# A change to a kernel

A Trainium2 kernel in raw Bass. Each change is traced through the code before it is run; then its result is given, and at the end why.

## The inputs

From the reference program:

~~~python
D_MODEL = 1024
BATCH = 1
SEQ = 512
DEPTH = 2
N_MIXERS = 2
NORM_EPS = 1e-6
MLA_HEADS = 8
MLA_Q_LORA = 384
MLA_KV_LORA = 256
MLA_NOPE = 128
MLA_ROPE = 64
MLA_V = 128
ROPE_THETA = 10000.0
ATTN_QBLOCK = 128
HG_HEADS = 8
HG_DK = D_MODEL // HG_HEADS
HG_DV = D_MODEL // HG_HEADS
HG_CHUNK = 64
PEER_HEADS = 8
PEER_NKEYS = 128
PEER_EXPERTS = PEER_NKEYS * PEER_NKEYS
PEER_QDIM = 256
PEER_HALF = PEER_QDIM // 2
PEER_TOPK = 16
PEER_TBLOCK = 128
kernel_name = 'hybrid_mla_hgrn2_peer'
_drawn_inputs = setup_inputs
def setup_inputs(seed: int = 0) -> dict:
    key = jax.random.key(seed)
    ks = jax.random.split(key, 20)
    n_a = (DEPTH + N_MIXERS - 1) // N_MIXERS
    n_b = DEPTH // N_MIXERS
    F = HG_HEADS * HG_DK
    E = HG_HEADS * HG_DV
    def nrm(k, shape, scale):
        return jax.random.normal(k, shape, jnp.float32) * scale
    def gain(k, shape):
        return 1.0 + 0.02 * jax.random.normal(k, shape, jnp.float32)
    return {
        'x': nrm(ks[0], (BATCH, SEQ, D_MODEL), 1.0),
        'positions': jnp.broadcast_to(jnp.arange(SEQ, dtype=jnp.int32), (BATCH, SEQ)),
        'ln_mix': gain(ks[1], (DEPTH, D_MODEL)),
        'ln_ffn': gain(ks[2], (DEPTH, D_MODEL)),
        'ln_final': gain(ks[3], (D_MODEL,)),
        'mla_w_in': nrm(ks[4], (n_a, D_MODEL, MLA_Q_LORA + MLA_KV_LORA + MLA_ROPE), D_MODEL ** -0.5),
        'mla_q_norm': gain(ks[5], (n_a, MLA_Q_LORA)),
        'mla_w_q_up': nrm(ks[6], (n_a, MLA_Q_LORA, MLA_HEADS * (MLA_NOPE + MLA_ROPE)), MLA_Q_LORA ** -0.5),
        'mla_kv_norm': gain(ks[7], (n_a, MLA_KV_LORA)),
        'mla_w_kv_up': nrm(ks[8], (n_a, MLA_KV_LORA, MLA_HEADS * (MLA_NOPE + MLA_V)), MLA_KV_LORA ** -0.5),
        'mla_w_out': nrm(ks[9], (n_a, MLA_HEADS * MLA_V, D_MODEL), (MLA_HEADS * MLA_V) ** -0.5),
        'hg_w_in': nrm(ks[10], (n_b, D_MODEL, 2 * F + 2 * E), D_MODEL ** -0.5),
        'hg_lb': nrm(ks[11], (DEPTH, F), 0.5),
        'hg_out_norm': gain(ks[12], (n_b, E)),
        'hg_w_out': nrm(ks[13], (n_b, E, D_MODEL), E ** -0.5),
        'peer_w_q': nrm(ks[14], (DEPTH, D_MODEL, PEER_HEADS * PEER_QDIM), D_MODEL ** -0.5),
        'peer_sub_keys': nrm(ks[15], (DEPTH, PEER_HEADS, 2, PEER_NKEYS, PEER_HALF), PEER_HALF ** -0.5),
        'peer_u': nrm(ks[16], (DEPTH, PEER_EXPERTS, D_MODEL), D_MODEL ** -0.5),
        'peer_v': nrm(ks[17], (DEPTH, PEER_EXPERTS, D_MODEL), (PEER_HEADS * PEER_TOPK) ** -0.5),
    }
def setup_inputs(seed=0):
    import zlib
    import numpy as np
    out = dict(_drawn_inputs(seed))
    spreads = {}
    factors = {'ln_mix': 3.158,
     'ln_ffn': 41.147,
     'ln_final': 9.027,
     'mla_q_norm': 8.0,
     'mla_kv_norm': 8.0,
     'hg_out_norm': 18.052}
    for name, (base, spread) in spreads.items():
        noise = np.random.default_rng([zlib.crc32(name.encode()), seed]).standard_normal(out[name].shape)
        drawn = base * np.exp(spread * noise) if base else spread * noise
        out[name] = __import__('jax').numpy.asarray(drawn.astype(out[name].dtype))
    for name, factor in factors.items():
        out[name] = (out[name] * factor).astype(out[name].dtype)
    return out
~~~

## The kernel

This version passes the check below. Parts that the changes do not touch are left out, as marked.

~~~python
from contextlib import ExitStack
import numpy as np
import concourse.bass as bass
from concourse import mybir
ALU = mybir.AluOpType
ACT = mybir.ActivationFunctionType
AX = mybir.AxisListType
F32 = mybir.dt.float32
F32R = mybir.dt.float32r
BF16 = mybir.dt.bfloat16
F16 = mybir.dt.float16
I32 = mybir.dt.int32
U32 = mybir.dt.uint32
P = 128
SEQ, DM = 512, 1024
TT = SEQ // P
KC = DM // P
HEADS = 8
EPS = 1e-6
Q_LORA, KV_LORA, NOPE, ROPE = 384, 256, 128, 64
QC, VC = Q_LORA // P, KV_LORA // P
Q_TILES = HEADS + HEADS * ROPE // P
PARTNER = [lane ^ 16 for lane in range(32)]
ATT_SCALE = float(NOPE + ROPE) ** -0.5
THETA = 10000.0
# ... lines 26 to 31 stand in the diff
SMALLEST_F = 2.0 ** -63
INV_2PI = 1.0 / (2.0 * np.pi)
ROUNDER = 12582912.0
TWO_PI = [6.28125, 0.0019350051879882812]
TWO_PI.append(2.0 * np.pi - TWO_PI[0] - TWO_PI[1])
PI_BELOW = 3.1415925
RING = 4
APART = 2
AFTER_VALUES = (TT - 1, *range(TT - 1))
GF = 4
GG = NKEYS // GF
DENSE_T = TT - 1
D = DENSE_T * P
FAR = TT - 1
QUADS = D // 4
HALF_QUADS = 8
HALF_TOK = 4 * HALF_QUADS
HALVES = QUADS // HALF_QUADS
ROWS = 6
EARLY_ROWS = 4
FIRST_GATHER = 12
FIRST_DVE_LOW = 36
ROUTES_AT = 38
FIRST_QUAD, END_QUAD = 41, 118
FAR_STEPS = NKEYS - 6
STREAM = [("z", 6), ("q_up", 5), ("k_up", 2), ("v_up", 2), ("mla_out", 8),
          ("pq0", 16), ("u0", NKEYS), ("v0", NKEYS),
          ("hg_q", 8), ("hg_f", 8), ("hg_i", 8), ("hg_g", 8), ("hg_out", 8),
          ("pq1", 16), ("u1", NKEYS), ("v1", NKEYS)]
BASE, N_TILES = {}, 0
for _name, _n in STREAM:
    BASE[_name] = N_TILES
    N_TILES += _n
C_ID, C_ONE, C_IOTA, C_CAUSAL, C_INV, C_SGN, C_COLS = 0, 128, 256, 384, 512, 513, 514
G_NAMES = [("mix0", KC), ("ffn0", KC), ("mix1", KC), ("ffn1", KC), ("q", QC), ("kv", VC), ("out", KC),
           ("lb0", KC), ("lb1", KC)]
G_AT, G_COLS = {}, 0
for _name, _n in G_NAMES:
    G_AT[_name] = G_COLS
    G_COLS += _n
ARENA = 26304
M_LEVEL, M_IOTA, M_PAIR, M_COLS = SEQ, SEQ + 8 * P, SEQ + 9 * P, SEQ + 9 * P + 2 * TOPK
GATE_UNIT = 4096.0
def quads_before(tile):
    return QUADS * min(max(tile - FIRST_QUAD, 0), END_QUAD - FIRST_QUAD) // (END_QUAD - FIRST_QUAD)
def dots_before(tile):
    first = FIRST_DVE_LOW - RING + 1
    return HK * min(max(tile - first, 0), NKEYS - first) // (NKEYS - first)
def dots_done_by(count):
    return next(t for t in range(NKEYS) if dots_before(t + 1) >= count)
def low_by_dve(n):
    return any(BASE[f"u{k}"] + FIRST_DVE_LOW <= n < BASE[f"v{k}"] + NKEYS for k in range(2))
def adds_before(step):
    return min(HK * step // FAR_STEPS, HK)
def lows_before(n):
    return sum(not low_by_dve(k) for k in range(n)), sum(low_by_dve(k) for k in range(n))
class Banks:
    def __init__(self):
        self.bank, self.before, self.ready, self.frees = {}, {}, {}, {}
        self.signals = 0
        self.count = {"act": 0, "dve": 0, "exp": 0, "state": 0, "kd": 0, "sum": 0, "spread": 0, "gate": 0}
        self.turn, self.last = {}, {}
    def add(self, key, frees, tile=None, banks=tuple(range(8))):
        n = self.turn.get(banks, 0)
        self.turn[banks] = n + 1
        bank = self.bank[key] = banks[n % len(banks)]
        self.before[key] = self.last.get(bank)
        self.last[bank] = key
        if tile is None:
            self.signals += 1
            self.ready[key] = ("ps_ready", self.signals)
        else:
            self.ready[key] = ("tile_used", tile + 1)
        self.count[frees] += 1
        self.frees[key] = (frees, self.count[frees])
SPREAD_AT = {(5, 6): 0, (6, 3): 1, (6, 6): 2, (7, 3): 3}
ROOTS = [(0, 4), (4, 7), (7, 8)]
def gate_parts(h, p):
    n = 8 * h + p
    return (2, 1, 2, 1, 1, 1, 0, 0)[(n - 4) % 8] if 4 <= n < 8 * HEADS - 4 else 0
def gate_finished(n):
    return n // 8 if n % 8 == 5 else None
def recurrence():
    part = 0
    while part < KC:
        yield "gate", 0, part
        part += 1
    for n in range(8 * HEADS + 2):
        h, p = divmod(n, 8)
        if n < 8 * HEADS:
            if p == 1:
                yield "kd", h, 0
            yield "a", h, p
            if p == 3:
                yield "st", h, 0
            if (h, p) in SPREAD_AT:
                yield "spread", SPREAD_AT[h, p], 0
            for k in range(gate_parts(h, p)):
                yield "gate", part // KC, part % KC
                part += 1
        if n >= 2 and (n - 2) % 8 == 7:
            yield "values", (n - 2) // 8, 0
            yield "ho", (n - 2) // 8, 0
        if n % 8 == 0 and n >= 16:
            yield "hss", n // 8 - 2, 0
    yield "spread", 4, 0
    yield "project", 0, 0
    yield "hss", HEADS - 1, 0
    yield "spread", 5, 0
    yield "spread", 6, 0
    yield "project", 2, 0
# ... lines 143 to 151 stand in the diff
    norm(0)
    for m in range(6):
        b.add(("z", m), "dve" if m == 5 else "act", BASE["z"] + m)
        if m in (3, 5):
            b.add(("zss", m // 5), "sum")
    for m in range(Q_TILES):
        end = 3 * m + 2
        last = end % 8 == 7 or m == Q_TILES - 1
        b.add(("q_up", m), "act" if m < HEADS else "dve", BASE["q_up"] + end // 8 if last else None)
    for m in range(8):
        end = 2 * m + 1
        b.add(("k_up", m), "act", BASE["k_up"] + end // 8 if end % 8 == 7 else None)
    for n in range(8):
        b.add(("v_up", n), "act", BASE["v_up"] + VC - 1 if n == 7 else None, (3, 4, 5, 6, 7))
        if n == 1:
            for k in range(AHEAD):
                b.add(("s", k), "exp", None, (0, 1, 2, 3))
    for n in range(AHEAD, 4 * HEADS + AHEAD + 1):
        if n < 4 * HEADS:
            b.add(("s", n), "exp", None, (0, 1, 2, 3))
        if AHEAD <= n < 4 * HEADS + AHEAD:
# ... lines 173 to 181 stand in the diff
            if n >= 1:
                b.add((f"sc{layer}", n - 1), "act")
        for n in range(2 * DENSE_T):
            b.add((f"v{layer}", n), "dve", BASE[f"v{layer}"] + NKEYS - 1 if n == 2 * DENSE_T - 1 else None,
                  (4, 5, 6, 7, 0, 1))
    peer(0)
    norm(2)
    for n in range(8):
        b.add(("hg_q", n), "act", BASE["hg_q"] + n)
    for n in range(8):
        b.add(("hg_f", n), "act", BASE["hg_f"] + n)
    eight("hg_i", BASE["hg_i"] + 7, "act", (2, 3, 6, 0, 1, 4, 5, 7))
    for what, h, p in recurrence():
        if what == "a":
            b.add(("a", h, p), "dve", None, (0, 1))
        elif what == "gate":
            if p == 0:
                b.add(("hg_g", h), "gate", BASE["hg_g"] + h, (6,))
        elif what not in ("values", "project"):
            b.add((what, h), *{"spread": ("spread", None, (4,)), "kd": ("kd", None, (4,)), "st": ("state", None, (5,)),
                               "ho": ("act", None, (7,)), "hss": ("sum", None, (5,))}[what])
    eight("hg_out", BASE["hg_out"] + 7, "dve", (0, 1, 2, 3, 6, 7, 5, 4))
    peer(1)
    return b
def model(nc, x, pos, consts, masks, gains, fgain, frows, mla_t, hg_t, pq_t, keys_t, u_t, u_rows, v_t, out):
    jobs = plan()
    ctx = ExitStack()
    with ctx:
        def sb(name, shape, dt=F32):
            return ctx.enter_context(nc.sbuf_tensor(name, shape, dt))
        sems = {}
        def sem(name):
            if name not in sems:
                sems[name] = ctx.enter_context(nc.semaphore(name))
            return sems[name]
        acts_dram = nc.dram_tensor("acts_dram", [NKEYS, P, D], F32, kind="Internal").ap()
        gates_dram = nc.dram_tensor("gates_dram", [GG, P, HALVES, GF, HALF_TOK], F32, kind="Internal").ap()
        PS = ctx.enter_context(nc.psum_tensor("PS", [P, 8, 512], F32))
        w_raw = sb("w_raw", [P, RING, 1024])
        w_hi = sb("w_hi", [P, RING, 1024], F32R)
        w_lo = sb("w_lo", [P, RING, 1024], F32R)
        x_hi = sb("x_hi", [P, KC, SEQ], F32R)
        x_lo = sb("x_lo", [P, KC, SEQ], F32R)
        resid = sb("resid", [P, TT, DM])
        const = sb("const", [P, C_COLS])
        mask_bits = sb("mask_bits", [P, M_COLS], mybir.dt.uint16)
        mask = mask_bits[:, :].bitcast(BF16)
        gain = sb("gain", [P, G_COLS])
        stat = sb("stat", [P, 16])
        arena = sb("arena", [P, ARENA])
        row_top, row_rec, row_bias, row_sum = (
            [stat[:, AHEAD * n + k:AHEAD * n + k + 1] for k in range(AHEAD)] for n in range(4))
        ident = const[:, C_ID:C_ID + P]
        ones = const[:, C_ONE:C_ONE + P]
        iota = const[:, C_IOTA:C_IOTA + P]
        causal = const[:, C_CAUSAL:C_CAUSAL + P]
        keep = mask[:, 0:SEQ]
        iota_pairs = mask[:, M_IOTA:M_PAIR].rearrange("p (e w) -> p e w", w=2)
        pair16 = mask[:, M_PAIR:M_COLS].rearrange("p (a w) -> p a w", w=2)
        level_mask = [mask[:, SEQ + P * n:SEQ + P * (n + 1)] for n in range(8)]
        def f32(ap):
            return ap.bitcast(F32)
        def cut(offset, *shape):
            n = int(np.prod(shape))
            ap = arena[:, offset:offset + n]
            if len(shape) == 1:
                return ap
            names = "abcd"[:len(shape)]
            return ap.rearrange(f"p ({' '.join(names)}) -> p {' '.join(names)}", **dict(zip(names, shape)))
        zT = cut(0, 5, SEQ)
        cosT, sinT = cut(3584, SEQ), cut(4096, SEQ)
        tmp = cut(4608, 4, SEQ)
        qn, kn = cut(6656, HEADS, SEQ), cut(10752, HEADS, SEQ)
        qr, kr = cut(14848, 4, SEQ), cut(16896, SEQ)
        vtok = cut(17408, TT, DM)
        pT = cut(21504, 2, TT, SEQ)
        prob = cut(0, AHEAD, SEQ)
        posi = tmp[:, 1, :].bitcast(I32)
        scaled = cut(22176, TT, DM)
        act_st = cut(0, RING, D)
# ... lines 262 to 321 left out
        def tile_order(k):
            return AFTER_VALUES if k in (2, 4) else tuple(range(TT))
# ... lines 324 to 332 left out
        def was_freed(eng, key):
            frees, count = jobs.frees[key]
            eng.wait_ge(freed[frees], count)
        def wait_low(eng, n):
            by_pool, by_dve = lows_before(n)
            if low_by_dve(n):
                eng.wait_ge(dve_low, by_dve + 1)
            else:
                eng.wait_ge(pool_low, by_pool + 1)
# ... lines 342 to 366 left out
        def _(sp):
# ... lines 368 to 371 left out
            def load_range(name, count, first=0):
                tiles = blocks[name]
                for k in range(first, first + count):
# ... lines 375 to 383 left out
            def experts(layer):
# ... lines 385 to 387 left out
                was_freed(sp, ("mla_out", 7) if layer == 0 else ("hg_out", 7))
# ... lines 389 to 440 left out
        def _(pool):
            def lows(first, end):
                for n in range(first, end):
# ... lines 444 to 446 left out
            def gather(layer, first, end):
                for k in range(first, end):
# ... lines 449 to 493 left out
        def _(act):
# ... lines 495 to 527 left out
            def norm(k, last_tile=None):
                rstd_of_resid(k)
                if k == 0:
                    for n in range(2):
                        high(n, n, 0)
                    act.wait_ge(sem("gain_in"), 16)
                else:
                    for n in range(last_tile - APART + 1, last_tile + 1):
                        next_high(n)
                for c in range(KC):
                    g = G_AT[["mix0", "ffn0", "mix1", "ffn1"][k]] + c
                    ready(act, ("xT", k, c))
                    act.activation(x_hi[:, c, :], PSb(("xT", k, c)), ACT.Copy,
                                   scale=gain[:, g:g + 1]).then_inc(sem("x_high"), 1)
# ... lines 542 to 544 left out
            norm(0)
# ... lines 546 to 626 left out
            for n in range(8 - APART):
                next_high(BASE["mla_out"] + n)
            def experts(layer):
# ... lines 630 to 633 left out
                norm(2 * layer + 1, bq - 1)
# ... lines 635 to 677 left out
                for s in range(2 * NKEYS):
# ... lines 679 to 685 left out
                    if s < 2 * NKEYS - APART:
# ... lines 687 to 697 left out
            norm(2, BASE["v0"] + NKEYS - 1)
# ... lines 699 to 723 left out
            def decay(h):
                act.wait_ge(sem("cumulated"), h + 1)
                if h >= 2:
                    was_freed(act, ("st", h - 2))
# ... lines 728 to 746 left out
            def roots(b):
                first, last = ROOTS[b]
                was_freed(act, ("hss", last - 1))
                act.activation(root_sq[:, first:last, :], mean_sq[:, first:last, :], ACT.Sqrt)\
# ... lines 751 to 765 left out
            was_freed(act, ("hg_i", 1))
# ... lines 767 to 805 left out
            for n in range(8 - APART):
# ... lines 807 to 810 left out
        def _(dve):
# ... lines 812 to 832 left out
            def norm(k, name=None, scale=scale_rows):
                for i in range(TT + 1):
                    if i == 1 and k in (2, 4):
                        scale(k, 0)
                    if i < TT and (i or k not in (2, 4)):
                        if name is not None:
                            add_to_resid(name, tile_order(k)[i])
                        if i >= 2 or i == 1 and k not in (2, 4):
                            scale(k, i - 1)
                        mean_square(k, i)
                    if i == TT:
                        scale(k, i - 1)
                if scale is not scale_rows:
                    return
                for c in range(KC):
                    g = G_AT[["mix0", "ffn0", "mix1", "ffn1"][k]] + c
                    dve.wait_ge(sem("x_high"), KC * k + c + 1)
                    free(dve.scalar_tensor_tensor(x_lo[:, c, :], PSb(("xT", k, c)), gain[:, g:g + 1],
                                                  f32(x_hi[:, c, :]), ALU.mult, ALU.subtract),
                         ("xT", k, c))
            def add_to_resid(name, t):
# ... lines 854 to 857 left out
                was_freed(dve, (name, 2 * t + 1))
                dve.sem_inc(sem("resid_done"), 1)
            dve.memset(stat[:, 12:13], 1.0).then_inc(sem("one_made"), 1)
            norm(0)
# ... lines 862 to 887 left out
            def latent_mean(n):
# ... lines 889 to 891 left out
                was_freed(dve, ("zss", n))
                dve.sem_inc(sem("latent_mean"), 1)
            def scale_latents(n, ms):
                dve.wait_ge(sem("latent_root"), n + 1)
                chain(dve.reciprocal(tmp[:, n, :], tmp[:, n, :]))
                for m in ms:
                    was_freed(dve, ("z", m))
# ... lines 899 to 916 left out
            was_freed(dve, ("q_up", Q_TILES - 1))
            dve.sem_inc(sem("rotated"), 1)
            def row_max(n):
# ... lines 920 to 922 left out
                if n >= AHEAD:
                    was_freed(dve, ("s", n - AHEAD))
# ... lines 925 to 937 left out
            for n in range(4 * HEADS):
                w = (n % 4 + 1) * P
                was_freed(dve, ("s", n))
# ... lines 941 to 1006 left out
            def experts(layer):
                bu, bv = BASE[f"u{layer}"], BASE[f"v{layer}"]
                norm(2 * layer + 1, "mla_out" if layer == 0 else "hg_out")
                dve.wait_ge(sem("far_gain_in"), 16 * (layer + 1))
                dve.tensor_tensor(far_x, scaled[:, FAR, :], far_gain, ALU.mult).then_inc(sem("far_scaled"), 1)
                for n in range(16):
                    was_freed(dve, (f"sc{layer}", n))
# ... lines 1014 to 1124 left out
            norm(2, "v0")
            out_gain = gain[:, G_AT["out"]:G_AT["out"] + HEADS]
            chain(dve.tensor_scalar(out_gain, out_gain, 0.5, None, ALU.mult))
            for h in range(HEADS):
                was_freed(dve, ("hg_f", h))
# ... lines 1130 to 1154 left out
            def mask_level(n):
# ... lines 1156 to 1164 left out
                was_freed(dve, ("a", h, p - 1))
# ... lines 1166 to 1183 left out
            def gate_head(h):
                was_freed(dve, ("ho", h))
                was_freed(dve, ("hg_g", h))
# ... lines 1187 to 1197 left out
            def head_rstd(b):
                first, last = ROOTS[b]
                dve.wait_ge(sem("head_root"), b + 1)
                dve.reciprocal(rstd[:, first:last, :], root_sq[:, first:last, :]).then_inc(sem("head_rstd"), 1)
            def gated(h):
# ... lines 1203 to 1205 left out
                was_freed(dve, ("spread", h))
# ... lines 1207 to 1211 left out
            for n in range(8 * HEADS):
                h, k = divmod(n, 8)
                scale_level(n)
                if n >= 2:
                    mask_level(n - 2)
                if k == 3 and h >= 2:
                    head_mean(h - 2)
                if gate_finished(n) is not None:
                    gate_silu(gate_finished(n))
                if k == 6:
                    dve.wait_ge(sem("decay"), h + 1)
                    states(h)
                if k == 7:
                    if h >= 1:
                        gate_head(h - 1)
                    dve.wait_ge(sem("level_x"), (h + 1) * LEVELS)
                    dve.tensor_tensor(gq[:, h, :], gq[:, h, :], e_all[:, h % 2, :], ALU.mult)\
                       .then_inc(sem("q_decayed"), 1)
                if (h, k) == (5, 5):
                    head_rstd(0)
                if (h, k) in ((6, 1), (6, 6), (7, 1), (7, 6)):
                    gated({(6, 1): 0, (6, 6): 1, (7, 1): 2, (7, 6): 3}[h, k])
                if (h, k) in ((7, 1), (7, 3), (7, 5)):
                    gated_low(k // 2)
            mask_level(8 * HEADS - 2)
            mask_level(8 * HEADS - 1)
            gated_low(3)
            head_mean(6)
            head_rstd(1)
            gated(4)
            gate_head(7)
            head_mean(7)
            gated(5)
            gated_low(4)
            head_rstd(2)
            gated(6)
            gated_low(5)
            gated(7)
            gated_low(6)
            gated_low(7)
            experts(1)
            dve.wait_ge(sem("product_made"), 2 * NKEYS)
            dve.sem_inc(sem("final_free"), 1)
            def scale_final(k, i):
                t = tile_order(k)[i]
                if i == 0:
                    dve.wait_ge(sem("fgain_in"), 16)
                reciprocal_root(k, i)
                dve.scalar_tensor_tensor(final[:, t, :], resid[:, t, :], stat[:, t:t + 1], final_gain,
                                         ALU.mult, ALU.mult).then_inc(sem("final_made"), 1)
            norm(4, "v1", scale_final)
        @block.tensor
        def _(pe):
            def begin(key):
                if jobs.before[key] is not None:
                    was_freed(pe, jobs.before[key])
            def end(mm, key):
                return mm.then_inc(sem(jobs.ready[key][0]), 1)
            def three(ps, wh, wl, xh, xl, start, stop):
                pe.matmul(ps, wh, xh, start=start, stop=False)
                pe.matmul(ps, wh, xl, start=False, stop=False)
                return pe.matmul(ps, wl, xh, start=False, stop=stop)
            def across(ps, slot, normed=None, first=0, last=KC):
                cols = ps.shape[-1]
                for kc in range(first, last):
                    if normed is not None:
                        was_freed(pe, ("xT", normed, kc))
                    w = slice(kc * P, (kc + 1) * P)
                    mm = three(ps, w_hi[:, slot, w], w_lo[:, slot, w], x_hi[:, kc, 0:cols], x_lo[:, kc, 0:cols],
                               kc == 0, kc == KC - 1)
                return mm
            def projection(name, m, normed=None):
                n = BASE[name] + m
                wait_low(pe, n)
                begin((name, m))
                end(across(PSb((name, m)), n % RING, normed if m == 0 else None), (name, m))
            def half_row(name, kcs, x_at, kc, n):
                slot, xc = (BASE[name] + kc) % RING, x_at + kc
                t, w = slice(n // 2 * P, n // 2 * P + P), slice(n % 2 * 512, n % 2 * 512 + 512)
                if kc == 0:
# ... lines 1292 to 1303 stand in the diff
                        if t == 0:
                            wait_low(pe, BASE[name] + kc)
                            x_wait(kc)
                        for n in (2 * t, 2 * t + 1):
                            mm = half_row(name, kcs, x_at, kc, n)
                            if kc == kcs - 1:
                                end(mm, (name, n))
                        if t == TT - 1 and kc < kcs - 1:
                            mm.then_inc(tile_used, 1)
            def norm(k):
                for i, t in enumerate(tile_order(k)):
                    pe.wait_ge(sem("scaled"), TT * k + i + 1)
                    for c in range(KC):
                        if i == 0:
                            begin(("xT", k, c))
                        mm = pe.transpose(PSb(("xT", k, c))[:, t * P:(t + 1) * P],
                                          scaled[:, t, c * P:(c + 1) * P], ident)
                        if i == TT - 1:
                            end(mm, ("xT", k, c))
            pe.wait_ge(sem("ident_in"), 16)
            norm(0)
            pe.wait_ge(sem("const_in"), 16)
            def sum_of_squares(n, ms):
                begin(("zss", n))
                for m in ms:
                    pe.wait_ge(sem("latent_sq"), m + 1)
                    mm = pe.matmul(PSb(("zss", n)), ones, qn[:, m, :], start=m == ms[0], stop=m == ms[-1])
                end(mm, ("zss", n))
            for k in range(4):
                projection("z", k, 0)
            sum_of_squares(0, range(QC))
            projection("z", 4)
            wait_low(pe, BASE["z"] + 5)
            begin(("z", 5))
            for kc in range(KC):
                mm = across(PSb(("z", 5)), (BASE["z"] + 5) % RING, None, kc, kc + 1)
                if kc < QC + VC:
                    mm.then_inc(sem("latent_room"), 1)
            end(mm, ("z", 5))
            sum_of_squares(1, range(QC, QC + VC))
            def blocks_of(name, count, kcs, x_at):
                for m in range(count):
                    begin((name, m))
                    for kc in range(kcs):
                        b = kcs * m + kc
                        n = BASE[name] + b // 8
                        w = slice(b % 8 * P, b % 8 * P + P)
                        if name == "q_up" and m == 0:
                            pe.wait_ge(sem("latent_low"), kc + 1)
                        if b % 8 == 0:
                            wait_low(pe, n)
                        mm = three(PSb((name, m)), w_hi[:, n % RING, w], w_lo[:, n % RING, w],
                                   x_hi[:, x_at + kc, :], x_lo[:, x_at + kc, :], kc == 0, kc == kcs - 1)
                        if b % 8 == 7 and kc < kcs - 1:
                            mm.then_inc(tile_used, 1)
                    end(mm, (name, m))
            blocks_of("q_up", Q_TILES, QC, 0)
            pe.wait_ge(sem("latent_low"), QC + VC)
            blocks_of("k_up", 8, VC, QC)
            def score(n):
                h, qt = n // 4, n % 4
                w, q, part = (qt + 1) * P, slice(qt * P, qt * P + P), slice(h % 2 * 64, h % 2 * 64 + 64)
                begin(("s", n))
                s = PSb(("s", n))[:, 0:w]
                pe.matmul(s, qn[:, h, q], kn[:, h, 0:w], start=True, stop=False)
                end(pe.matmul(s, qr[part, h // 2, q], kr[part, 0:w], start=False, stop=True), ("s", n))
            for t in range(TT):
                for kc in range(VC):
                    if t == 0:
                        wait_low(pe, BASE["v_up"] + kc)
                    for n in (2 * t, 2 * t + 1):
                        mm = half_row("v_up", VC, QC, kc, n)
                        if kc == VC - 1:
                            end(mm, ("v_up", n))
                    if t == TT - 1 and kc < VC - 1:
                        mm.then_inc(tile_used, 1)
                if t == 0:
                    pe.wait_ge(sem("rotated"), 1)
# ... lines 1382 to 1393 stand in the diff
                        mm = pe.transpose(PSb(("pT", k))[:, j * P:(j + 1) * P],
                                          prob[:, k % AHEAD, j * P:(j + 1) * P], ident)
                    end(mm, ("pT", k))
                if n > AHEAD and (n - AHEAD) % 4 == 0:
                    h = (n - AHEAD) // 4 - 1
# ... lines 1399 to 1410 stand in the diff
                    pe.sem_inc(gates_made, 4)
                norm(2 * layer + 1)
                for n in range(17):
                    if n < 16:
                        key = (f"pq{layer}", n)
                        wait_low(pe, bq + n)
                        begin(key)
                        end(across(PSb(key), (bq + n) % RING, 2 * layer + 1 if n == 0 else None), key)
                    if n >= 1:
                        key = (f"sc{layer}", n - 1)
                        begin(key)
                        if n == 1:
                            pe.wait_ge(sem("keys_in"), 16 * (layer + 1))
                        was_freed(pe, (f"pq{layer}", n - 1))
                        for t in range(TT):
                            mm = pe.matmul(PSb(key)[:, t * P:(t + 1) * P], qT[:, (n - 1) % 2, t * P:(t + 1) * P],
                                           keysT[:, n - 1, :], start=True, stop=True)
                        end(mm, key)
                was_freed(pe, (f"sc{layer}", 15))
                def route_rows():
                    for n in range(3):
                        pe.wait_ge(*((sem("routed"), layer + 1) if n < 2 else (sem("gates"), layer + 1)))
                        for t in range(DENSE_T):
                            src = ids[:, n, t, :] if n < 2 else top[:, t].rearrange("p h k -> p (h k)")
                            mm = pe.transpose(PS[:, 4 + n, t * P:(t + 1) * P], src, ident)
                        mm.then_inc(sem("routeT_ps"), 1)
                def spread(q):
                    pe.wait_ge(sem("routeT"), layer + 1)
                    pe.wait_ge(onehots, QUADS // 2 * layer + q // 2 + 1)
                    pe.wait_ge(gate_moved, QUADS * layer + q + 1)
                    o = q // 2 % 2
                    for k in range(4):
                        for w in range(2):
                            mm = pe.matmul(PS[:, 4 + q % 4, k * P:(k + 1) * P], onehot1[:, o, q % 2 * 4 + k],
                                           onehot2[:, o, w, q % 2 * 4 + k], start=w == 0, stop=w == 1)
                    mm.then_inc(gates_made, 1)
                for c in range(NKEYS):
                    if c == ROUTES_AT:
                        route_rows()
                    for q in range(quads_before(c), quads_before(c + 1)):
                        spread(q)
                    wait_low(pe, bu + c)
                    pe.wait_ge(gelu_done, NKEYS * layer + c + 1)
                    across(PS[:, c % 4, 0:D], (bu + c) % RING).then_inc(tile_used, 1)
                pe.wait_ge(gate_moved, QUADS * (layer + 1) + 4)
                def value_rows(c, n):
                    xh, xl = product_at(x_hi, c), product_at(x_lo, c)
                    key, w = (f"v{layer}", n), slice(n % 2 * 512, n % 2 * 512 + 512)
                    mm = three(PSb(key), xh[:, n // 2], xl[:, n // 2], w_hi[:, (bv + c) % RING, w],
                               w_lo[:, (bv + c) % RING, w], c == 0, c == NKEYS - 1)
                    return end(mm, key) if c == NKEYS - 1 else mm
                for c in range(NKEYS - APART):
                    wait_low(pe, bv + c)
                    pe.wait_ge(sem("product_low"), NKEYS * layer + c + 1)
                    for n in range(2 * DENSE_T):
                        if c == 0 and n == 4:
                            pe.wait_ge(gelu_done, NKEYS * (layer + 1) + 2)
                        mm = value_rows(c, n)
                    mm.then_inc(tile_used, 1)
                for t in range(DENSE_T):
                    for c in range(NKEYS - APART, NKEYS):
                        if t == 0:
                            wait_low(pe, bv + c)
                            pe.wait_ge(sem("product_low"), NKEYS * layer + c + 1)
                        for n in (2 * t, 2 * t + 1):
                            mm = value_rows(c, n)
                        if t == DENSE_T - 1 and c < NKEYS - 1:
                            mm.then_inc(tile_used, 1)
                pe.wait_ge(gelu_done, NKEYS * (layer + 1) + 4)
            experts(0)
            norm(2)
            for name in ("hg_q", "hg_f"):
                for m in range(8):
                    projection(name, m, 2 if name == "hg_q" else None)
            token_major("hg_i", 8, 0, lambda kc: None, APART)
            def upper(ap, p):
                return ap.rearrange("p (b s m) -> p b s m", s=2, m=P >> p)[:, :, 1]
            for what, h, p in recurrence():
                if what == "kd":
                    begin(("kd", h))
# ... lines 1491 to 1510 left out
                elif what == "st":
                    begin(("st", h))
                    if h == 0:
                        was_freed(pe, ("hg_i", 7))
                    was_freed(pe, ("kd", h))
# ... lines 1516 to 1545 left out
                elif what == "project":
                    for kc in (h, h + 1):
                        wait_low(pe, BASE["hg_out"] + kc)
                        pe.wait_ge(sem("gated_low"), kc + 1)
                        for n in range(4):
                            half_row("hg_out", 8, 0, kc, n)
                elif what == "values":
                    begin(("ho", h))
                    was_freed(pe, ("a", h, LEVELS))
# ... lines 1555 to 1559 left out
                else:
                    was_freed(pe, ("st", h))
# ... lines 1562 to 1567 left out
            for kc in range(4):
                for n in range(4, 8):
                    mm = half_row("hg_out", 8, 0, kc, n)
                mm.then_inc(tile_used, 1)
            token_major("hg_out", 8, 0, lambda kc: pe.wait_ge(sem("gated_low"), kc + 1), APART, 4)
# ... lines 1573 to 1646 left out
~~~

## The check

Each version is built for the chip and then run in the instruction-level simulator with its race detector on. The run must end, and the outputs must be finite and agree with the reference within bounds. A version can fail by a data race, a semaphore race, a deadlock, NaN or inf, wrong values, a read of memory that it has not written, or a refusal by the build. The simulator fills memory that was never written with NaN and refuses most reads of bytes that still belong to an earlier tile.

## Change 1, to the kernel above

~~~diff
--- before.py
+++ after.py
@@ -26,6 +26,7 @@
 NKEYS, TOPK = 128, 16
 HK = HEADS * TOPK
 AHEAD = 3
+OUT_EARLY = [(0, 0), (0, 1), (1, 0), (1, 1), (0, 2), (0, 3)]
 LEVELS = 7
 STAIRS = 8 * TOPK + 8
 LOWEST = -3.0e38
@@ -143,9 +144,9 @@
     yield "spread", 7, 0
 def plan():
     b = Banks()
-    def norm(k):
+    def norm(k, banks=tuple(range(8))):
         for c in range(KC):
-            b.add(("xT", k, c), "dve")
+            b.add(("xT", k, c), "dve", None, banks)
     def eight(name, last_tile, frees, banks=tuple(range(8))):
         for n in range(8):
             b.add((name, n), frees, last_tile if n == 7 else None, banks)
@@ -173,9 +174,10 @@
             b.add(("pT", n - AHEAD), "act", None, (4, 5))
         if n > AHEAD and (n - AHEAD) % 4 == 0:
             b.add(("o", (n - AHEAD) // 4 - 1), "dve", None, (6, 7))
-    eight("mla_out", BASE["mla_out"] + 7, "dve")
+    after_heads = (0, 1, 2, 3, 4, 6, 5, 7)
+    eight("mla_out", BASE["mla_out"] + 7, "dve", after_heads)
     def peer(layer):
-        norm(2 * layer + 1)
+        norm(2 * layer + 1, tuple(range(8)) if layer else after_heads)
         for n in range(17):
             if n < 16:
                 b.add((f"pq{layer}", n), "act", BASE[f"pq{layer}"] + n)
@@ -1292,12 +1294,13 @@
                     begin((name, n))
                 return three(PSb((name, n)), x_hi[:, xc, t], x_lo[:, xc, t], w_hi[:, slot, w],
                              w_lo[:, slot, w], kc == 0, kc == kcs - 1)
-            def token_major(name, kcs, x_at, x_wait, apart=1, first=0):
+            def token_major(name, kcs, x_at, x_wait, apart=1, first=0, early=()):
                 for kc in range(first, kcs - apart):
                     wait_low(pe, BASE[name] + kc)
                     x_wait(kc)
                     for n in range(8):
-                        mm = half_row(name, kcs, x_at, kc, n)
+                        if (kc, n) not in early:
+                            mm = half_row(name, kcs, x_at, kc, n)
                     mm.then_inc(tile_used, 1)
                 for t in range(TT):
                     for kc in range(kcs - apart, kcs):
@@ -1382,12 +1385,19 @@
                     was_freed(pe, ("k_up", 7))
                     for n in range(AHEAD):
                         score(n)
+            def out_rows(parts):
+                for kc, n in parts:
+                    wait_low(pe, BASE["mla_out"] + kc)
+                    was_freed(pe, ("o", kc))
+                    half_row("mla_out", 8, 0, kc, n)
             for n in range(AHEAD, 4 * HEADS + AHEAD + 1):
                 if n < 4 * HEADS:
                     score(n)
                 if AHEAD <= n < 4 * HEADS + AHEAD:
                     k = n - AHEAD
                     h, qt = k // 4, k % 4
+                    if k == 4 * HEADS - 1:
+                        out_rows([(kc, n) for kc in range(2) for n in range(2)])
                     pe.wait_ge(sem("prob"), k + 1)
                     begin(("pT", k))
                     for j in range(qt + 1):
@@ -1399,12 +1409,14 @@
                     begin(("o", h))
                     if h == 0:
                         was_freed(pe, ("v_up", 7))
+                    if h == HEADS - 1:
+                        out_rows([(0, 2), (0, 3)])
                     was_freed(pe, ("pT", 4 * h + 3))
                     for j in range(TT):
                         mm = pe.matmul(PSb(("o", h))[:, j * P:SEQ], vtok[:, j, h * P:(h + 1) * P],
                                        pT[:, h % 2, j, j * P:SEQ], start=j == 0, stop=j == TT - 1)
                     end(mm, ("o", h))
-            token_major("mla_out", 8, 0, lambda kc: was_freed(pe, ("o", kc)), APART)
+            token_major("mla_out", 8, 0, lambda kc: was_freed(pe, ("o", kc)), APART, 0, OUT_EARLY)
             def experts(layer):
                 bu, bv, bq = BASE[f"u{layer}"], BASE[f"v{layer}"], BASE[f"pq{layer}"]
                 if layer == 0:
~~~

### Trace

**Step 1. The hunks in order.**
- Hunk 1 adds `OUT_EARLY`, six (kc, n) pairs.
- Hunk 2 gives the `norm` of `plan()` a `banks` tuple.
- Hunk 3 puts `mla_out` and the layer-0 `xT` jobs on `after_heads = (0,1,2,3,4,6,5,7)`.
- Hunk 4 lets `token_major` skip pairs in `early`. The `tile_used` increment stays.
- Hunk 5 adds `out_rows` and calls it before the transposes of pT 31, for kc 0, 1 and n 0, 1. It touches PSUM, `w_hi`, `w_lo`, `x_hi` and `x_lo`.
- Hunk 6 calls `out_rows([(0,2),(0,3)])` before the matmuls of o 7, and passes `OUT_EARLY` to `token_major`.

**Step 2. Banks of mla_out.** `turn` is kept per tuple, so the new tuple starts at 0. mla_out 0..7 get banks 0,1,2,3,4,6,5,7. The scores cycle over 0..3, so their last owners are s28, s29, s30, s31 in banks 0..3. pT30 and pT31 hold 4 and 5; o6 and o7 hold 6 and 7. `before` is thus s28, s29, s30, s31, pT30, o6, pT31, o7 for n = 0..7. No job that PE issues after the early rows touches banks 0..3 before mla_out finishes: pT31 is in 5, o7 in 7.

**Step 3. Banks after mla_out.** Does removing jobs from the `range(8)` tuple shift later users, such as the hard-coded `PS[:, c % 4, 0:D]` and `PS[:, 4 + n, ...]`? The turns before mla_out are 8 (norm) + 8 (z, zss) + 12 (q_up) + 8 (k_up) = 36. Formerly pq0 began at 36 + 16 = 52, bank 4. Now it begins at 36, also bank 4. Sixteen is a multiple of 8, so every later job keeps its bank.

The layer-0 xT jobs take turns 8..15 of the new tuple: 0,1,2,3,4,6,5,7. pq0 1 lands in bank 5, whose last owner is now xT c=6. `self.last` is per bank, so `before` names that key. The hand-over is exact.

**Step 4. Counts.** Order of `add` calls is unchanged, so every `ps_ready` value and every `dve` free count is unchanged. `eight` still gives tile None to n<7 and the last tile to n=7. The early rows call `half_row` without `end`, so they increment nothing. In `token_major`, kc=0 skips n=0..3 and kc=1 skips 0, 1. n=7 is never early, so `mm` is always fresh and each kc makes its one `tile_used` increment after the last reader of that slot.

**Step 5. Each product exactly once.** The first call does (0,0),(0,1),(1,0),(1,1); the second does (0,2),(0,3). Together that is `OUT_EARLY`. For each n, kc=0 comes first with start=True and `begin`. n=0 runs kc 0, 1, then 2..5, then 6, 7. n=2 runs kc 0 early and kc 1 in `token_major`. Is a partial sum spoiled by another start? The Trainium skill says that a first matmul clears the written bits of its whole bank over the quadrants written. Each n owns a bank, and the other starts (pT31, o7, later mla_out rows) fall in banks 4..7, or in banks 2 and 3 for their own n. Sums in 0..3 survive.

**Step 6. Python names.** `out_rows` loops over local `kc, n`, and the comprehension has its own `n`, so the outer `n` stays 34. `half_row` takes slot (15+kc)%4 = 3 for kc=0 and 0 for kc=1. Operands and shapes are those of the old calls.

**Step 7. Early bank access against ACT and DVE.** At n=34, k=31, all 32 scores are issued. mla_out 0 waits for the `exp` free of s28 (count 29), mla_out 1 for 30. At n=35, mla_out 2 and 3 wait for 31 and 32. This is the guard under which banks 0..3 were recycled between scores. DVE's `row_max` also reads scores, and the exponential takes `row_bias` from it; the exact lines are left out. The same `frees` entry is used by `begin(("s", n+4))`, which needs all readers done.

**Step 8. Do those exps need blocked PE work?** `prob` has three slots. Exp 28 reuses the slot of pT25 and exp 29 that of pT26. All transposes up to pT30 stand ahead of the first `out_rows`. Exp 31 needs pT28, and pT31 is already issued before the second call. No cycle comes from there.

**Step 9. Activations.** `was_freed(pe, ("o", kc))` for kc 0, 1 is the wait that `token_major` used before reading `x_hi[:, kc]` and `x_lo[:, kc]`. o0 and o1 were issued at n=7 and n=11, far before n=34. DVE must have evacuated them for banks 6 and 7 to pass to o2 and o3 (`begin`), and those are issued too. This wait is already satisfied. In the second call kc=0 again holds.

**Step 10. Weights: could wait_low block for ever?** mla_out tiles are 15 and 16 (6+5+2+2=15). Slots 3 and 0 held k_up tiles 11 and 12, long used. PE waits `pool_low` >= 16 and 17. Which ACT instruction makes highs 15 and 16? `norm(0)` makes highs 0 and 1 directly, and the later norms call `next_high` on the last APART=2 tiles of the stage. The printed loop `next_high(BASE["mla_out"] + n)`, n=0..5, leaves 15 and 16 to calls in the left-out ACT lines. If those stood after ACT's copy of pT31, PE would stall before pT31 and never end. Their place is not visible. The early list uses only kc 0 and 1, which agrees with highs made before the heads. No printed line shows a cycle.

**Step 11. Slot reuse.** Highs 17 and 18 go to slots 1 and 2, which held v_up 13 and 14, used already. Tile 19 goes to slot 3 and needs tile 15's `tile_used`, which comes only after kc=0, n=7. The early reads of slot 3 precede it on PE, whose matmuls complete in program order by the Trainium skill.

**Step 12. Remaining waits.** In `token_major`, kc=0 now begins n=4..7, waiting pT30, o6, pT31, o7. All are issued earlier and their copies need nothing from mla_out. `begin(("xT", 1, c))` waits mla_out c freed; DVE frees these in rising n in `add_to_resid`, and `scaled` needs no xT. The swap 6,5 would matter to a DVE access that spans two banks; hg_out already uses the descending pair 5,4, while the body of `add_to_resid` is left out.

**Step 13. Weighing.** Bank ownership, counts and group starts all close. The riskiest new access is the early write of mla_out 0 to 3 into score banks, closed by `begin` through `was_freed(pe, jobs.before[key])`. The residual risk is a deadlock over where ACT makes highs 15 and 16. The forecast is a pass.

Verdict before the run: it passes the check (chance of passing: 85 in 100).

### Result

The version passed the check.

## Why change 1 passed

A near version deadlocked:

~~~text
DeadlockException: Deadlock detected!
simulate(): machine quiescent with 32 timeline(s) still parked — deadlock:
  core 0 I-103: parked on SemWait { wait: SyncWait { sync_type: semaphore, id: 111, ant_name: Some("pool_low"), wait_mode: sem_ge_imm, wait_value: Some(20), wait_reg: None }, receive_overhead_ns: 0 }
  core 0 I-10736: parked on SemWait { wait: SyncWait { sync_type: semaphore, id: 179, ant_name: Some("o_high"), wait_mode: sem_ge_imm, wait_value: Some(8), wait_reg: None }, receive_overhead_ns: 7 }
[cut]
~~~

From that version to this one:

~~~diff
--- before.py
+++ after.py
@@ -145,7 +145,7 @@
 def plan():
     b = Banks()
-    def norm(k):
+    def norm(k, banks=tuple(range(8))):
         for c in range(KC):
-            b.add(("xT", k, c), "dve")
+            b.add(("xT", k, c), "dve", None, banks)
     def eight(name, last_tile, frees, banks=tuple(range(8))):
         for n in range(8):
@@ -175,7 +175,8 @@
         if n > AHEAD and (n - AHEAD) % 4 == 0:
             b.add(("o", (n - AHEAD) // 4 - 1), "dve", None, (6, 7))
-    eight("mla_out", BASE["mla_out"] + 7, "dve")
+    after_heads = (0, 1, 2, 3, 4, 6, 5, 7)
+    eight("mla_out", BASE["mla_out"] + 7, "dve", after_heads)
     def peer(layer):
-        norm(2 * layer + 1)
+        norm(2 * layer + 1, tuple(range(8)) if layer else after_heads)
         for n in range(17):
             if n < 16:
~~~

The easiest break is `begin` inside `half_row`. `out_rows` runs it for n = 0 and 1 before the transposes of pT 31, and for n = 2 and 3 before the matmuls of o 7. With `after_heads` these jobs sit in banks 0 to 3, whose last owners are s28 to s31. PE has issued all four scores by then, so `was_freed(pe, jobs.before[key])` waits only for exponentials that need nothing behind it in PE's queue.

The near version left `mla_out` on the default tuple, whose turn stands at 36. Its n = 0 to 3 therefore fall in banks 4, 5, 6, 7, behind pT30, pT31, o6 and o7. The first `out_rows` would begin n = 1 and wait for ACT to free pT31, whose transposes stand after that wait on PE. The second call has the same fault with o7 in bank 7, but it is never reached.

The rule is in the code: a job's `before` must already be issued by the engine that waits on it. The message fits. The wait on `o_high` for 8 is likely the consumer of the eighth head, which never comes. The wait on `pool_low` for 20 is likely tile 19, whose slot 3 waits for tile 15 to be used. The excerpt shows no PE wait, so PE's place comes from the code.

On a chip. No chip run of this version is shown, and a pass in the simulator leaves that open.

The trace in hindsight. The forecast was right. Step 2 decided it, with steps 7 and 8: it listed the owners as s28 to s31 for n = 0 to 3, and pT31 and o7 only for n = 6 and 7, which are not early. Recounted, the 36 turns, the bank of pq0, tiles 15 and 16 and their slots 3 and 0 hold. Step 10 rested on left-out ACT lines for where highs 15 and 16 are made; the pass settles that they come in time. Step 7 left open the unseen `row_max` and exponential lines, and step 12 the body of `add_to_resid` with the swapped banks 6 and 5; the simulator reported no race or wrong value there.

To carry over. When PE work is moved ahead of later jobs in its own queue, recount the PSUM bank of each moved job and check that the previous owner its `begin` waits on has already been issued on PE.
